# A change to a kernel

A Trainium2 kernel in raw Bass. Each change is traced through the code before it is run; then its result is given, and at the end why.

## The inputs

From the reference program:

~~~python
D_MODEL = 1024
BATCH = 1
SEQ = 512
DEPTH = 1
ATTN_HEADS = 8
ATTN_HEAD_DIM = 64
ATTN_WIDTH = ATTN_HEADS * ATTN_HEAD_DIM
GMLP_GROUPS = 8
GMLP_GROUP_DIM = 64
GMLP_WIDTH = GMLP_GROUPS * GMLP_GROUP_DIM
MIX_WIDTH = ATTN_WIDTH + GMLP_WIDTH
IN_COLS = 3 * ATTN_WIDTH + 2 * GMLP_WIDTH
Q_BLOCK = 128
GMLP_CHUNK = 128
PEER_HEADS = 8
PEER_N_KEYS = 128
PEER_N_EXPERTS = PEER_N_KEYS * PEER_N_KEYS
PEER_QUERY_DIM = 256
PEER_HALF = PEER_QUERY_DIM // 2
PEER_TOPK = 16
PEER_TOKEN_BLOCK = 128
PLE_DIM = 256
LN_EPS = 1e-5
DEEPNORM_ALPHA = (2.0 * DEPTH) ** 0.25
DEEPNORM_BETA = (8.0 * DEPTH) ** -0.25
kernel_name = "hybrid_sb_attn_gmlp_peer_deepnorm"
_drawn_inputs = setup_inputs
def setup_inputs(seed: int = 0) -> dict:
    key = jax.random.key(seed)
    ks = jax.random.split(key, 24)
    f32 = jnp.float32
    n = lambda k, shape, s: jax.random.normal(k, shape, f32) * s
    L = DEPTH
    return {
        "x": n(ks[0], (BATCH, SEQ, D_MODEL), 1.0),
        "p": n(ks[1], (DEPTH, BATCH, SEQ, PLE_DIM), 1.0),
        "w_in": n(ks[2], (L, D_MODEL, IN_COLS), D_MODEL ** -0.5),
        "attn_out_g": 1.0 + n(ks[3], (L, ATTN_WIDTH), 0.05),
        "gmlp_vn_g": 1.0 + n(ks[4], (L, GMLP_WIDTH), 0.05),
        "gmlp_vn_b": n(ks[5], (L, GMLP_WIDTH), 0.02),
        "gmlp_ws": n(ks[6], (L, GMLP_GROUPS, GMLP_CHUNK, GMLP_CHUNK), GMLP_CHUNK ** -0.5),
        "gmlp_bs": 1.0 + n(ks[7], (L, GMLP_GROUPS, GMLP_CHUNK), 0.1),
        "gmlp_out_g": 1.0 + n(ks[8], (L, GMLP_WIDTH), 0.05),
        "w_out": n(ks[9], (L, MIX_WIDTH, D_MODEL), MIX_WIDTH ** -0.5 * DEEPNORM_BETA),
        "ln1_g": 1.0 + n(ks[10], (L, D_MODEL), 0.05),
        "ln1_b": n(ks[11], (L, D_MODEL), 0.02),
        "peer_wq": n(ks[12], (L, D_MODEL, PEER_HEADS * PEER_QUERY_DIM), D_MODEL ** -0.5),
        "peer_subkeys": n(ks[13], (L, PEER_HEADS, 2, PEER_N_KEYS, PEER_HALF), PEER_HALF ** -0.5),
        "peer_u": n(ks[14], (L, PEER_N_EXPERTS, D_MODEL), D_MODEL ** -0.5),
        "peer_v": n(ks[15], (L, PEER_N_EXPERTS, D_MODEL), DEEPNORM_BETA),
        "ln2_g": 1.0 + n(ks[16], (L, D_MODEL), 0.05),
        "ln2_b": n(ks[17], (L, D_MODEL), 0.02),
        "ple_wproj": n(ks[18], (L, PLE_DIM, D_MODEL), PLE_DIM ** -0.5 * DEEPNORM_BETA),
        "ple_wgate": n(ks[19], (L, D_MODEL, D_MODEL), D_MODEL ** -0.5),
        "ple_bgate": n(ks[20], (L, D_MODEL), 0.02),
        "ln3_g": 1.0 + n(ks[21], (L, D_MODEL), 0.05),
        "ln3_b": n(ks[22], (L, D_MODEL), 0.02),
    }
def setup_inputs(seed=0):
    import zlib
    import numpy as np
    out = dict(_drawn_inputs(seed))
    spreads = {}
    factors = {'gmlp_vn_b': 3.793, 'ln2_b': 2.969, 'ple_bgate': 29.207, 'ln3_b': 2.835}
    for name, (base, spread) in spreads.items():
        noise = np.random.default_rng([zlib.crc32(name.encode()), seed]).standard_normal(out[name].shape)
        drawn = base * np.exp(spread * noise) if base else spread * noise
        out[name] = __import__('jax').numpy.asarray(drawn.astype(out[name].dtype))
    for name, factor in factors.items():
        out[name] = (out[name] * factor).astype(out[name].dtype)
    return out
~~~

## The kernel

This version passes the check below. Parts that the changes do not touch are left out, as marked.

~~~python
import math
from contextlib import ExitStack
import numpy as np
import concourse.bass as bass
from concourse import mybir
FP32 = mybir.dt.float32
U32 = mybir.dt.uint32
I32 = mybir.dt.int32
ALU = mybir.AluOpType
ACT = mybir.ActivationFunctionType
AX = mybir.AxisListType
P = 128
D = 1024
S = 512
NT = S // P
KD = D // P
AH, DH = 8, 64
AW = AH * DH
G = 8
WB = AW // P
PH, TOPK, NKEY = 8, 16, 128
QD = 256
# ... lines 23 to 32 left out
HALF = D // 2
REST = S - P
# ... lines 35 to 44 stand in the diff
for _u in range(NU):
    RUN.append(0 if _u == 0 else RUN[-1] + (UNITS[_u][0] != UNITS[_u - 1][0]))
NR = RUN[-1] + 1
# ... lines 48 to 70 stand in the diff
           (19, 20), (21, 22), (23, 24), (25, 27), (28, 29), (30, 32), (33, 35))
NP = len(PIECES)
# ... lines 73 to 77 left out
BATCHES = ([(0, range(8)), (1, range(4)), (1, range(4, 8))]
# ... lines 79 to 85 left out
OUT_PARTS = {
    1: dict(p1=1, p2=3, p3=6, p4=7, rms=1, a1=4, a2=5,
            s0=8, a3=9, a4=9, s1=9, mv=11, n0=13, n1=14),
    2: dict(p1=1, p2=2, p3=3, p4=10, rms=1, a1=4, a2=6,
            s0=7, a3=7, a4=14, s1=14, mv=14, n0=15, n1=19),
# ... lines 91 to 97 stand in the diff
    return 5 if m == 0 else 2
def av_bank(m):
    return 1 if m == 0 else 4
def piece_of(t, i):
    return NP + 7 * (t - 1) + i
# ... lines 103 to 106 left out
        self.sem, self.n = sem, 0
    def inc(self, instruction, by=1):
        instruction.then_inc(self.sem, by)
        self.n += by
def build(nc, a, out):
    ctx = ExitStack()
    with ctx:
        def sb(name, shape, dt=FP32):
            return ctx.enter_context(nc.sbuf_tensor(name, shape, dt))
        def sem(name):
            return ctx.enter_context(nc.semaphore(name))
        ident = sb("ident", [P, P])
        neg_tri = sb("neg_tri", [P, P])
        neg_one = sb("neg_one", [P, P])
        neg_mask = sb("neg_mask", [P, P])
# ... lines 122 to 124 left out
        arena = sb("arena", [P, 50688])
# ... lines 126 to 144 left out
        qs = sb("qs", [P, QD])
# ... lines 146 to 164 left out
        at = [0]
        def take(n):
            at[0] += n
            return arena[:, at[0] - n:at[0]]
        ring = take(RING * 2 * D)
        w_k, w_q, w_v, w_gu = take(4096), take(4096), take(4096), take(4096)
        w_late = arena[:, at[0] - 8192:at[0]]
        subk = take(PH * 2 * NKEY)
# ... lines 173 to 179 stand in the diff
        gv_flat = take(3 * AW)
        vn_g, vn_b = take(AW), take(AW)
        ln1_g, ln1_b = take(D), take(D)
        rows = ring.rearrange("p (r n) -> p r n", r=RING)
        late_sum = rows[:, LATE % RING, PART:2 * D]
# ... lines 185 to 200 left out
        fix0T = cands[0:2, 0:P]
        pre_rows = cands[0:2, P:3 * P]
# ... lines 203 to 209 stand in the diff
        w_outG = w_gu.rearrange("p (c n) -> p c n", c=WB)
        kT = kT_flat.rearrange("p (b s) -> p b s", b=WB)
        v_tok = v_flat.rearrange("p (t c) -> p t c", t=NT)
        wsT = v_flat[:, AW:AW + G * P].rearrange("p (g t) -> p g t", g=G)
        bs_b = v_flat[:, AW + G * P:].rearrange("p (b t) -> p b t", b=WB)
        xT_0 = x1T_0.rearrange("p (k n) -> p k n", k=KD)
# ... lines 216 to 239 stand in the diff
        psf = ps[:, :, :].rearrange("p b n -> p (b n)")
        def pair(b):
            return psf[:, b * 512:b * 512 + D]
# ... lines 243 to 261 left out
        subk0_in = sem("subk0_in")
        wout0_in = [sem(f"wout0_in{i}") for i in range(5)]
# ... lines 264 to 270 stand in the diff
        l_masked = sem("l_masked")
        a_masked = sem("a_masked")
# ... lines 273 to 282 left out
        z_done = sem("z_done")
# ... lines 284 to 287 left out
        av_done = sem("av_done")
        attn_sq = sem("attn_sq")
        attn_kept = sem("attn_kept")
        gm_ready = sem("gm_ready")
        gm_sq = sem("gm_sq")
# ... lines 293 to 305 left out
        x_scaled = sem("x_scaled")
# ... lines 307 to 318 left out
        piece_done = sem("piece_done")
        piece_taken = [sem("piece_taken0"), sem("piece_taken1")]
        dve_at = sem("dve_at")
        act_at = sem("act_at")
        q_done = sem("q_done")
        qs_ready = sem("qs_ready")
        score_done = sem("score_done")
        score_used = sem("score_used")
# ... lines 327 to 339 left out
        run_added = sem("run_added")
# ... lines 341 to 343 left out
        cols_kept = sem("cols_kept")
        sums_done = sem("sums_done")
# ... lines 346 to 348 left out
        mean_spread = sem("mean_spread")
        bias_spread = sem("bias_spread")
# ... lines 351 to 356 stand in the diff
        embedding_done = sem("embedding_done")
        gate_ready = sem("gate_ready")
# ... lines 359 to 365 left out
        def _(sp):
# ... lines 367 to 371 left out
            def load_gv():
                sp.dma_start(ring[:, 12288:12288 + AW * GV_RING], a["w_gv"][:, 0:AW * GV_RING]).then_inc(wgv_in[0], 16)
# ... lines 374 to 388 left out
            sp.dma_start(rows0[0:KD, :], a["ln1_g"][0, :].rearrange("(k n) -> k n", k=KD)).then_inc(small_in, 16)
            sp.dma_start(rows0[KD:2 * KD, :], a["ln1_b"][0, :].rearrange("(k n) -> k n", k=KD)).then_inc(small_in, 16)
            sp.dma_start(rows0[2 * KD:, :], a["gmlp_bs"][0]).then_inc(small_in, 16)
            sp.dma_start(wsT, a["wsT"][:, :, :]).then_inc(ws_in, 16)
            sp.dma_start(vn_g, a["gmlp_vn_g"][0, :].partition_broadcast(P)).then_inc(vn_in, 16)
            sp.dma_start(vn_b, a["gmlp_vn_b"][0, :].partition_broadcast(P)).then_inc(vn_in, 16)
            for j in range(2):
                part = slice(j * 2048, (j + 1) * 2048)
                sp.dma_start(w_v[:, part], a["w_v"][:, part]).then_inc(wv_in[j], 16)
# ... lines 398 to 404 stand in the diff
            sp.dma_start(ln1_g, a["ln1_g"][0, :].partition_broadcast(P)).then_inc(ln1_in, 16)
            sp.dma_start(ln1_b, a["ln1_b"][0, :].partition_broadcast(P)).then_inc(ln1_in, 16)
            sp.dma_start(xT, a["xT"][:, :, P:S]).then_inc(xT_in, 16)
            sp.dma_start(subk[:, 2 * NKEY:], a["subk"][:, 2 * NKEY:]).then_inc(subk_in, 16)
            for half in range(2):
                sp.dma_start(bs_b[half * DH:(half + 1) * DH, :, :],
                             a["gmlp_bs"][0].rearrange("(b h) t -> h b t", h=2)[half]
# ... lines 412 to 429 stand in the diff
                    sp.dma_start(out[0, t * P:(t + 1) * P, j * HALF:(j + 1) * HALF],
                                 x2[t][:, j * HALF:(j + 1) * HALF]).then_inc(out_done, 16)
            for u in range(1, 6):
                load_wq(u)
            sp.wait_ge(piece_done, 13)
            sp.dma_start(w_outG, a["w_out"][:, 4:8, :]).then_inc(wout_in[1], 16)
# ... lines 436 to 453 stand in the diff
                store(TAILS[i], i)
            sp.wait_ge(out_done, 2 * 16 * NT)
        @block.gpsimd
        def _(pool):
            nc.gpsimd.memset(ident[:, :], 0.0).then_inc(const_ready, 1)
            nc.gpsimd.memset(neg_tri[:, :], -1.0).then_inc(const_ready, 1)
            nc.gpsimd.memset(neg_one[:, :], -1.0).then_inc(const_ready, 1)
            nc.gpsimd.memset(neg_mask[:, :], MASKED).then_inc(const_ready, 1)
# ... lines 462 to 507 left out
        def _(pe):
            mm = nc.tensor.matmul
# ... lines 510 to 641 left out
            def sum_squares(bank, squares, c):
                for b in range(WB):
                    i = mm(ps[:, bank, c:c + 1], squares[:, b, :], ones[:, :], start=(b == 0), stop=(b == WB - 1))
                return i
# ... lines 646 to 659 left out
            def x_transposes(t, j):
                if j == 0:
                    pe.wait_ge(attn_kept, X_AFTER[t] + 1)
                else:
                    pe.wait_ge(x_scaled, 2 * t)
# ... lines 665 to 679 stand in the diff
                               x1T[t][:, k, :], start=(k == 0), stop=(k == KD - 1))
# ... lines 681 to 689 stand in the diff
            for _ in range(2):
                mm(blocks(7), neg_one[:, :], neg_one[:, :].unsqueeze(1).to_broadcast([P, WB, P]), start=True, stop=True,
                   skip_group_check=True)
            pe.wait_ge(const_ready, 9)
            for j in range(2):
                pe.wait_ge(x0_in[j], 16)
                transposes(5 + j, x1_0, j).then_inc(x0_tr, 1)
# ... lines 697 to 701 left out
            project_0(0, w_k, wk_in, KD // 2, KD).then_inc(proj_done, 1)
            project_0(1, w_q, wqp_in, 0, KD).then_inc(proj_done, 1)
# ... lines 704 to 743 left out
            for c in range(WB):
                if c != 1:
                    pe.wait_ge(wout0_in[(2, 2, 3, 4)[c]], 16)
                for j in range(2):
                    i = mm(ps[:, 5 + j, :], gmT[0][:, c, :], w_out0[:, 4 + c, j * HALF:(j + 1) * HALF],
                           start=False, stop=(c == WB - 1), skip_group_check=True)
                    if c == WB - 1:
                        i.then_inc(out0_done, 1)
# ... lines 752 to 758 stand in the diff
                    for k in range(4 * j, 4 * j + 4):
                        if half == 0:
                            pe.wait_ge(pre_kept, k + 1)
                        i = mm(ps[:, 5 + half, 0:P + 2], wq[0][k][:, half * P:(half + 1) * P], pre_T[:, k, :],
                               start=(k == 0), stop=(k == KD - 1), skip_group_check=True)
                    if j == 1:
                        i.then_inc(query0_done if half == 0 else q_done, 1)
# ... lines 766 to 776 left out
            for half in range(2):
                pe.wait_ge(pre_rows_kept, half + 1)
                mm(ps[:, half, 0:NKEY], fix0T, pre_rows[:, half * NKEY:(half + 1) * NKEY], start=False, stop=True,
                   skip_group_check=True).then_inc(half0_done if half == 0 else score_done, 1)
# ... lines 781 to 787 left out
            for j in range(2):
                pe.wait_ge(x1_ready, j + 1)
                transposes(5 + j, x1_0, j).then_inc(x1T0_tr, 1)
            project_gv(2, x_cols(1), GV_RING, KD).then_inc(proj_done, 1)
            def piece_half(p, half):
# ... lines 793 to 802 left out
                if half == 1:
                    i.then_inc(piece_done, 1)
            def out_piece(t, i):
                p = piece_of(t, i)
                bank = piece_bank(p)
                wait_taken(p - 2)
                if i == 0:
# ... lines 810 to 816 stand in the diff
                        pe.wait_ge(wout_in[1], 16)
                    project_half(bank, gmT[t], w_outG, i // 2).then_inc(piece_done, 1)
                elif i in (2, 4):
# ... lines 820 to 822 left out
                    project_half(bank, attnT[t], w_outA, i // 2 - 1).then_inc(piece_done, 1)
# ... lines 824 to 846 stand in the diff
                if k0 == KD - 2:
                    mm(ps[0:2, 4 + j, :], iota16[0:1, 0:2], b_gate[0:1, j * HALF:(j + 1) * HALF],
                       start=False, stop=True, skip_group_check=True).then_inc(sums_done, 1)
            def y_transposes(i):
                t = TAILS[i]
                if i == 0:
# ... lines 853 to 858 stand in the diff
            def gate_product(i, c0, c1, k0, k1, bank, place=0):
                t = TAILS[i]
# ... lines 861 to 865 left out
                if k1 == KD:
                    m.then_inc(gate_done, 1)
            def spread_mean():
                pe.wait_ge(sums_kept, 1)
                pe.wait_ge(picks_ready, 2)
                for j in range(2):
                    k = mm(ps[:, 4 + j, :], picks[:, 0, :], sum_rows[:, j * HALF:(j + 1) * HALF], start=True, stop=True)
                k.then_inc(mean_spread, 1)
# ... lines 874 to 886 stand in the diff
                    for half in range(2):
                        if step == HALF_AT[p][half]:
                            piece_half(p, half)
                for t in range(1, NT):
# ... lines 891 to 900 left out
                for t in range(1, NT):
# ... lines 902 to 908 left out
                            out_piece(t, i)
# ... lines 910 to 918 stand in the diff
                    if step == SUMS_AT + k:
                        weight_sums(k // 4, k % 4 * 2)
                if step == SPREAD_SUMS_AT:
# ... lines 922 to 945 left out
            def combine(u, c):
                r = RUN[u]
                first = c == 0 and (u == 0 or RUN[u - 1] != r)
                last = c == TOPK - 1 and u == RUN_END[r]
# ... lines 950 to 966 left out
            for u in range(NU):
                for c in range(TOPK):
                    combine(u, c)
                    if u == 0 and c == 0:
                        query(1)
                    if u == 0 and c == 1:
                        pe.wait_ge(subk_in, 16)
                        key_scores(1)
# ... lines 975 to 982 stand in the diff
                        background(u * NG + c // 2)
            last = NT - 1
            quarters = [(c * QD, (c + 1) * QD, (6, 7, run_bank(NR - 1), run_bank(NR - 1) + 1)[c]) for c in range(4)]
            pe.wait_ge(ple_used, 2 * last)
            pe.wait_ge(score_used, NU)
            pe.wait_ge(run_added, NR + 1)
            for c, (c0, c1, bank) in enumerate(quarters):
                if c == 1:
                    transposes(4, acc[last], 0).then_inc(y_tr, 1)
                    pe.wait_ge(late_added, TOPK - LATE)
                    transposes(5, late_sum, 0).then_inc(last_summed, 1)
                if c == 2:
                    pe.wait_ge(run_added, NR + 2)
                    transposes(5, acc[last], 1).then_inc(y_tr, 1)
# ... lines 997 to 1000 left out
        def _(act):
            fn = nc.scalar.activation
# ... lines 1003 to 1010 left out
            def log_terms(m):
# ... lines 1012 to 1015 left out
                fn(e[:, :, 0:w], e[:, :, 0:w], ACT.Exp, scale=-1.0).then_inc(act_at, 1)
                act.wait_ge(act_at, 2 * m + 2)
                fn(e[:, :, 0:w], e[:, :, 0:w], ACT.Ln, bias=1.0).then_inc(log_ready, 1)
            def exp_args(m):
# ... lines 1020 to 1023 left out
                fn(e[:, :, 0:w], ps[:, z_bank(m):z_bank(m) + 2, 0:w], ACT.Exp).then_inc(a_ready, 1)
            def square_attn(m):
# ... lines 1026 to 1028 left out
                act.wait_ge(av_done, m + 1)
                if m in (3, 7):
                    act.wait_ge(piece_done, piece_of(t - 1, 0) + 1)
                fn(asq[:, p0:p0 + np_, :], blocks(av_bank(m))[:, 0:np_, :], ACT.Square).then_inc(attn_sq, 1)
            def square_gm(t):
# ... lines 1034 to 1040 stand in the diff
            def scale_x(t, j):
                act.wait_ge(x_tr, 2 * (t - 1) + j + 1)
                fn(x1[t][:, 4 * j:4 * j + 4, :], blocks(4), ACT.Copy, scale=ALPHA).then_inc(x_scaled, 1)
            def keep_gv(t):
# ... lines 1045 to 1053 stand in the diff
                fn(expv[:, i, :], best[:, i, :], ACT.Exp, bias=negmax[:, i:i + 1],
                   accum_out=esum[:, i:i + 1]).then_inc(exp_ready, 1)
            def keep_x1T(t, j):
                dst = x1T[t][:, 4 * j:4 * j + 4, :]
                if t == 0:
                    act.wait_ge(x1T0_tr, j + 1)
                    fn(dst, blocks(5 + j), ACT.Copy).then_inc(x1T_ready, 1)
                else:
                    p = piece_of(t, 5 + j)
                    act.wait_ge(piece_done, p + 1)
                    if t == 1 and j == 0:
                        act.wait_ge(gm_ready, NT)
                    fn(dst, blocks(piece_bank(p)), ACT.Copy).then_inc(piece_taken[p % 2], 1)
            act.preload_act_table_set("natural_log_exp_and_others")
            act.wait_ge(x0_tr, 1)
            fn(xT_0[:, 0:WB, :], blocks(5), ACT.Copy).then_inc(xT0_kept[0], 1)
            act.wait_ge(proj_done, 2)
            fn(q_tok0, ps[:, 1, :], ACT.Copy, scale=QSCALE).then_inc(q0_tok, 1)
            act.wait_ge(q0_tr, 1)
            fn(q_0, blocks(4), ACT.Copy).then_inc(q0_kept, 1)
# ... lines 1074 to 1088 left out
            for k in range(KD):
                act.wait_ge(pre_tr, k // 4 + 1)
                fn(pre_T[:, k, 0:P], ps[:, (4, 7)[k // 4], k % 4 * P:(k % 4 + 1) * P], ACT.Copy,
                   scale=ln1_cols[:, k:k + 1]).then_inc(pre_kept, 1)
            for half in range(2):
                act.wait_ge(q_done if half else query0_done, 1)
                fn(pre_q[:, half, :], ps[:, 5 + half, 0:P + 2], ACT.Copy).then_inc(pre_q_kept, 1)
                if half == 0:
                    act.wait_ge(pre_rows_done, 1)
                    fn(pre_rows[:, 0:NKEY], ps[0:2, 2, 0:NKEY], ACT.Copy).then_inc(pre_rows_kept, 1)
            act.wait_ge(fix0_tr, 1)
            fn(fix0T, ps[0:2, 4, 0:P], ACT.Copy).then_inc(fix0_kept, 1)
            act.wait_ge(pre_rows_done, 2)
            fn(pre_rows[:, NKEY:2 * NKEY], ps[0:2, 2, NKEY:2 * NKEY], ACT.Copy).then_inc(pre_rows_kept, 1)
# ... lines 1103 to 1106 left out
            def keep_piece(p):
                kind, b = PIECES[p]
                act.wait_ge(piece_done, p + 1)
                src = ps[:, piece_bank(p), 0:REST].rearrange("p (t n) -> p t n", t=3)
                if kind == "q":
# ... lines 1112 to 1120 stand in the diff
            def keep_bias(j):
                act.wait_ge(bias_spread, j + 1)
                fn(gate_bias[:, j * HALF:(j + 1) * HALF], ps[:, 6, :], ACT.Copy).then_inc(bias_kept, 1)
            def keep_columns():
                act.wait_ge(cols_done, 1)
                fn(gcols[:, :, :], ps[:, 6, 0:2 * KD].rearrange("p (i k) -> p k i", i=2), ACT.Copy).then_inc(cols_kept, 1)
            def gate_sigmoid(i, n, c0, c1):
                act.wait_ge(gate_arg, 2 * i + n + 1)
                fn(gate[:, c0:c1], gate[:, c0:c1], ACT.Sigmoid).then_inc(gate_ready, 1)
            def activate(u, g):
# ... lines 1131 to 1136 left out
                fn(gel[:, i, cols], hid[:, i, cols], ACT.Gelu).then_inc(gel_ready, 1)
# ... lines 1138 to 1145 left out
                if ends:
                    c = cols.stop
                    act.wait_ge(dots_done, NU * TOPK)
                    fn(gel[:, i, c:c + 1], hid[:, i, c:c + 1], ACT.Gelu).then_inc(gel_ready, 1)
                    act.wait_ge(gel_ready, NU * NG + 1)
                    fn(actv[:, i, c:c + 1], gel[:, i, c:c + 1], ACT.Copy, scale=gates[:, i, c:c + 1])\
                        .then_inc(actv_ready, 1)
            def background(step):
# ... lines 1154 to 1165 left out
                        if step == out_step(t, f"n{j}") + 2:
                            keep_x1T(t, j)
# ... lines 1168 to 1176 stand in the diff
                    keep_sums()
                for j in range(2):
                    if step == SPREAD_SUMS_AT + 3 + 4 * j:
                        keep_bias(j)
                for i in range(NT - 1):
# ... lines 1182 to 1198 left out
            for u in range(NU):
                for g in range(NG):
                    activate(u, g)
                    if u == 0 and g < NT - 1:
# ... lines 1203 to 1210 stand in the diff
                act.wait_ge(last_var, i + 1)
                fn(rtmp[:, 0:1], var_e[:, 0:1], ACT.Sqrt).then_inc(last_root, 1)
# ... lines 1213 to 1217 left out
        def _(dve):
# ... lines 1219 to 1510 left out
            def add_run(r):
                t = RUN_TILE[r]
                dve.wait_ge(slot_free, (RUN_END[r] + 1) * TOPK)
                if RUN_TILE.index(t) == r:
                    v.scalar_tensor_tensor(out=acc[t], in0=x1T_flat[t], scalar=ALPHA, in1=pair(run_bank(r)),
                                           op0=ALU.mult, op1=ALU.add).then_inc(run_added, 1)
                else:
                    v.tensor_tensor(acc[t], pair(run_bank(r)), acc[t], ALU.add).then_inc(run_added, 1)
            def add_half(j, bank):
                half = acc[NT - 1][:, j * HALF:(j + 1) * HALF]
                v.tensor_tensor(half, ps[:, bank, :], half, ALU.add).then_inc(run_added, 1)
            def add_late(c):
# ... lines 1523 to 1525 left out
                dve.wait_ge(actv_ready, (NU - 1) * TOPK + c + 1)
                if c == LATE:
                    v.tensor_scalar(r, r, weight, None, ALU.mult).then_inc(late_added, 1)
                else:
                    dve.wait_ge(late_added, c - LATE)
                    v.scalar_tensor_tensor(out=late_sum, in0=r, scalar=weight, in1=late_sum, op0=ALU.mult, op1=ALU.add)\
# ... lines 1532 to 1538 stand in the diff
            def pick_rows():
                for i, factor in enumerate((1.0 / D, -1.0)):
                    v.tensor_scalar(picks[:, i, :], neg_one[0:2, :], ident[0:2, i:i + 1], factor, ALU.mult, ALU.mult)\
# ... lines 1542 to 1547 left out
            def gate_args(i, n, c0, c1, bank):
                dve.wait_ge(gate_done, 2 * i + n + 1)
                v.scalar_tensor_tensor(out=gate[:, c0:c1], in0=ps[:, bank, 0:c1 - c0], scalar=rstd[:, 0:1],
                                       in1=gate_bias[:, c0:c1], op0=ALU.mult, op1=ALU.add).then_inc(gate_arg, 1)
# ... lines 1552 to 1559 left out
            def add_embedding(i, n, c0, c1, bank, place, chunk):
                part = gate[:, c0:c1]
                dst = x2[TAILS[i]][:, c0:c1]
# ... lines 1563 to 1571 left out
            def background(at_step):
# ... lines 1573 to 1617 left out
                for i in range(NT - 1):
# ... lines 1619 to 1627 left out
                    if at_step == b + GATE_ARG:
                        gate_args(i, 0, 0, HALF, 6)
                        gate_args(i, 1, HALF, D, 4)
                    if at_step == b + ADD_0:
                        add_embedding(i, 0, 0, HALF, 5, 0, 0)
                    if at_step == b + ADD_1:
                        add_embedding(i, 1, HALF, D, 6, 0, 1)
# ... lines 1635 to 1640 stand in the diff
                for g in range(NG):
                    if u == 1 and g == 0:
                        norm_gates(1)
# ... lines 1644 to 1650 stand in the diff
                        if g in (first, first + 1):
# ... lines 1652 to 1660 left out
                    if u == NU - 1 and g == 6:
                        dve.wait_ge(slot_free, (NU - 1) * TOPK + LATE)
                        add_half(1, run_bank(NR - 1) + 1)
                    background(u * NG + g)
            last = NT - 1
            free = 2 - run_bank(NR - 1)
            c, i = TOPK - 1, (NU - 1) % 4
            dve.wait_ge(gel_ready, NU * NG + 1)
# ... lines 1669 to 1734 left out
~~~

## The check

Each version is built for the chip and then run in the instruction-level simulator with its race detector on. The run must end, and the outputs must be finite and agree with the reference within bounds. A version can fail by a data race, a semaphore race, a deadlock, NaN or inf, wrong values, a read of memory that it has not written, or a refusal by the build. The simulator fills memory that was never written with NaN and refuses most reads of bytes that still belong to an earlier tile.

## Change 1, to the kernel above

~~~diff
--- before.py
+++ after.py
@@ -35,10 +35,11 @@
 LATE = TOPK - 5
 GV_RING = 5
 PART = D + HALF
-UNITS = ([(0, h, 0) for h in range(PH)]
-         + [(1, 7, 0), (1, 6, 0), (1, 5, 0), (1, 4, 0), (2, 4, 0), (2, 3, 0), (1, 3, 0), (1, 2, 0)]
-         + [(2, 2, 0), (3, 2, 0), (3, 1, 0), (2, 1, 0), (1, 1, 0), (1, 0, 0), (2, 0, 0), (3, 0, 0)]
-         + [(3, 7, 0), (2, 7, 0), (2, 5, 0), (2, 6, 1), (3, 5, 0), (3, 6, 1), (3, 4, 0), (3, 3, 1)])
+A, G_, H, K, V = range(5)
+UNITS = ([(0, h, A) for h in range(PH - 1)] + [(0, 7, G_)]
+         + [(1, 7, G_), (1, 6, A), (1, 5, A), (1, 4, H), (2, 4, H), (2, 5, A), (2, 7, G_), (1, 3, K)]
+         + [(1, 2, V), (3, 3, K), (3, 4, H), (3, 5, A), (1, 0, H), (1, 1, A), (2, 1, A), (2, 0, H)]
+         + [(2, 3, K), (2, 2, V), (2, 6, A), (3, 2, V), (3, 6, A), (3, 7, G_), (3, 0, H), (3, 1, A)])
 NU = len(UNITS)
 assert sorted((t, h) for t, h, _ in UNITS) == [(t, h) for t in range(NT) for h in range(PH)]
 RUN = []
@@ -48,23 +49,28 @@
 RUN_TILE = [UNITS[RUN.index(r)][0] for r in range(NR)]
 RUN_END = [NU - 1 - RUN[::-1].index(r) for r in range(NR)]
 TAILS = (0, 1, 2, 3)
-TAIL_AT = {0: 155, 1: 187, 2: 227}
+TAIL_AT = {0: 155, 1: 187, 2: 219}
 Y_STATS, GATE_1, EMBED_0, GATE_ARG, Y_RESCALE = 2, 8, 11, 12, 10
 Y_VAR = {0: 3, 1: 4, 2: 3}
 ADD_0, EMBED_1, ADD_1 = 18, 17, 20
 LAST_VAR = {0: 26, 1: 26, 2: 22}
-assert RUN_END[NR - 1 - RUN_TILE[::-1].index(1)] == 21 and RUN_END[NR - 1 - RUN_TILE[::-1].index(2)] == 27
+assert RUN_END[NR - 1 - RUN_TILE[::-1].index(1)] == 21 and RUN_END[NR - 1 - RUN_TILE[::-1].index(2)] == 26
 def run_bank(r):
     return 2 if r >= 3 and r % 2 else 0
+EARLY = {24: (15, 14), 29: (16, 2), 23: (18, 14), 30: (19, 2), 31: (20, 14)}
+QUERIES = sorted(range(1, NU), key=lambda u: EARLY.get(u, (u - 2, 10)))
+Q_NO = {u: i + 1 for i, u in enumerate(QUERIES)}
+def kept_early(u, c):
+    return [v for v in EARLY if EARLY[v] == (u, c)]
 def wq_load(u):
-    n, held = 0, None
-    fresh = False
-    for t, h, b in UNITS[:u + 1]:
-        fresh = False
-        if b == UNITS[u][2]:
-            if h != held:
-                n, held, fresh = n + 1, h, True
-    return fresh, n
+    n, held, last, before, fresh = 0, None, None, None, False
+    for v in [0] + QUERIES[:Q_NO[u]]:
+        if UNITS[v][2] == UNITS[u][2]:
+            fresh = UNITS[v][1] != held
+            if fresh:
+                n, held, before = n + 1, UNITS[v][1], last
+            last = v
+    return fresh, n, before
 PIECES = (("k", 0), ("k", 1), ("q", 0), ("q", 1), ("k", 2), ("v", 1), ("k", 3), ("q", 2), ("q", 3),
           ("gu", 0), ("gu", 1), ("gu", 2), ("gu", 3), ("v", 2), ("v", 3))
 HALF_AT = ((2, 3), (4, 5), (6, 7), (8, 9), (10, 11), (12, 13), (14, 15), (16, 17),
@@ -91,7 +97,8 @@
     3: dict(p1=2, p2=5, p3=6, p4=7, rms=5, a1=6, a2=7,
             s0=8, a3=9, a4=9, s1=11, mv=12, n0=13, n1=19),
 }
-SPREAD_AT, COLUMNS_AT, PICK_AT, SUMS_AT, SPREAD_SUMS_AT, SCALE_AT = 120, 130, 131, 133, 143, 147
+COLUMNS_AT, PICK_AT, SUMS_AT, SPREAD_SUMS_AT, SCALE_AT = 130, 131, 133, 143, 147
+SPREAD_AT = (134, 136, 138, 140, 168, 170, 172, 174)
 def out_step(t, part):
     return OUT_AT[t] + OUT_PARTS[t][part]
 def z_bank(m):
@@ -173,7 +180,6 @@
         wq_a = take(KD * QD)
         x1_0 = take(D)
         x1T_0 = take(D)
-        wq_b = w_k.rearrange("p (i n) -> p i n", i=2)[:, :, 0:D]
         kT_flat = take(WB * S)
         v_flat = take(NT * AW)
         xT_flat = take(KD * REST)
@@ -203,7 +209,7 @@
         q_rest = w_k[:, 0:1536].rearrange("p (t b n) -> p t b n", t=3, b=WB)
         gu_rest = w_k[:, 1536:3072].rearrange("p (t b n) -> p t b n", t=3, b=WB)
         asq = w_k[:, 3072:3584].rearrange("p (b n) -> p b n", b=WB)
-        gsq = w_k[:, 3584:4096].rearrange("p (b n) -> p b n", b=WB)
+        gsq = [f.rearrange("p (b n) -> p b n", b=WB) for f in (w_k[:, 3584:4096], w_k[:, 3584:4096], w_q[:, 0:512])]
         e_buf = [w_q[:, 2048 * i:2048 * i + 1024].rearrange("p (i n) -> p i n", i=2) for i in range(2)]
         l_buf = [w_q[:, 2048 * i + 1024:2048 * i + 2048].rearrange("p (i n) -> p i n", i=2) for i in range(2)]
         w_outA = w_v.rearrange("p (c n) -> p c n", c=WB)
@@ -216,24 +222,27 @@
         xT = xT_flat.rearrange("p (k n) -> p k n", k=KD)
         gv = [gv_0] + [gv_flat[:, (t - 1) * AW:t * AW] for t in range(1, NT)]
         x1 = [x1_0.rearrange("p (k n) -> p k n", k=KD)] + [xT[:, :, (t - 1) * P:t * P] for t in range(1, NT)]
-        x1T_flat = [x1T_0, gv_flat[:, 0:D], arena[:, at[0] - 3 * D:at[0] - 2 * D], w_q[:, 0:D]]
+        x1T_flat = [x1T_0, gv_flat[:, 0:D], w_k[:, 0:D], w_q[:, 0:D]]
         x1T = [f.rearrange("p (k n) -> p k n", k=KD) for f in x1T_flat]
-        acc = [x1_0, w_k[:, 0:D], w_k[:, D:2 * D], w_k[:, 3 * D:4 * D]]
+        acc = [x1_0, w_q[:, D:2 * D], w_q[:, 3 * D:4 * D], w_k[:, 3 * D:4 * D]]
         x2 = x1T_flat
         gate_bias = ln1_g
         picks = ln1_g[0:2, D - 2 * P:D].rearrange("p (i n) -> p i n", i=2)
         gain_rows = ln1_g[0:2 * KD, 0:P]
         w_gate = w_late.rearrange("p (k n) -> p k n", k=KD)
-        w_proj = w_q[:, D:3 * D].rearrange("p (k n) -> p k n", k=2)
-        gate = w_q[:, 3 * D:4 * D]
+        w_proj = (w_q[:, 2 * D:3 * D], w_k[:, D:2 * D])
+        gate = arena[:, at[0] - 3 * D:at[0] - 2 * D]
         sum_rows = gate[0:2, :]
         ln2_g, ln2_b = kT_flat[:, 0:D], kT_flat[:, D:2 * D]
-        ln3_g, ln3_b = v_flat[:, 0:D], v_flat[:, D:2 * D]
-        b_gate = w_k[:, 2 * D:3 * D]
+        ln3_g, ln3_b = w_k[:, 2 * D:3 * D], x1_0
+        b_gate = w_q[:, 2 * D:3 * D]
         pT = ln1_b.rearrange("p (k s) -> p k s", k=2)
         gains = (ln2_g, ln2_b, ln3_g, ln3_b)
-        wq = [[wq_a[:, k * QD:(k + 1) * QD] for k in range(KD)],
-              [wq_b[:, k // 4, k % 4 * QD:(k % 4 + 1) * QD] for k in range(KD)]]
+        wq_homes = [(wq_a,), (gate, gv_flat[:, D:D + AW], w_k[:, 1536:2048]),
+                    (x1T_0, w_k[:, 2048:2560], w_k[:, 3584:4096]), (kT_flat,), (v_flat,)]
+        wq = [[home[:, i:i + QD] for home in homes for i in range(0, home.shape[-1], QD)] for homes in wq_homes]
+        early_q = {29: gv_flat[:, D:D + QD], 23: subk[:, 4 * QD:5 * QD], 30: subk[:, 5 * QD:6 * QD],
+                   31: gv_flat[:, D + QD:D + 2 * QD]}
         attnT = [q_0] + [q_rest[:, t - 1, :, :] for t in range(1, NT)]
         gmT = [gmT_0] + [gu_rest[:, t - 1, :, :] for t in range(1, NT)]
         ps = ctx.enter_context(nc.psum_tensor("ps", [P, 8, 512], FP32))
@@ -264,7 +273,7 @@
         wout_in = [sem("wout_in0"), sem("wout_in1")]
         ln1_in = sem("ln1_in")
         subk_in = sem("subk_in")
-        wq_in = [sem("wq_in0"), sem("wq_in1")]
+        wq_in = [sem(f"wq_in{b}") for b in range(5)]
         tail_in = sem("tail_in")
         const_ready = sem("const_ready")
         ws_masked = sem("ws_masked")
@@ -351,6 +360,9 @@
         bias_kept = sem("bias_kept")
         gate_arg = sem("gate_arg")
         gain_in = sem("gain_in")
+        ln2_in = sem("ln2_in")
+        ln3_in = sem("ln3_in")
+        proj_in = sem("proj_in")
         gain_spread = sem("gain_spread")
         gain_kept = sem("gain_kept")
         gate_done = sem("gate_done")
@@ -398,7 +410,7 @@
             load_parts(w_gu, "w_gu", wgu_in)
             sp.dma_start(gA[:, :], a["gA"][:, :]).then_inc(gain_cols_in, 16)
             sp.dma_start(gG[:, :], a["gG"][:, :]).then_inc(gain_cols_in, 16)
-            sp.dma_start(wq_a.rearrange("p (k n) -> p k n", k=KD), a["wq"][0]).then_inc(wq_in[0], 16)
+            sp.dma_start(wq_a.rearrange("p (k n) -> p k n", k=KD), a["wq"][0]).then_inc(wq_in[A], 16)
             sp.dma_start(subk[:, 0:2 * NKEY], a["subk"][:, 0:2 * NKEY]).then_inc(subk0_in, 16)
             for i, (c0, c1) in enumerate(WOUT_PARTS):
                 sp.dma_start(w_out0[:, c0:c1, :], a["w_out"][:, c0:c1, :]).then_inc(wout0_in[i], 16)
@@ -412,18 +424,27 @@
                              .partition_broadcast(DH)).then_inc(bs_in, 16)
             def load_wq(u):
                 b = UNITS[u][2]
-                if not wq_load(u)[0]:
+                fresh, n, before = wq_load(u)
+                if not fresh:
                     return
-                before = [v for v in range(u) if UNITS[v][2] == b]
-                if before:
-                    sp.wait_ge(q_done, before[-1] + 1)
-                else:
-                    sp.wait_ge(gate_done, 2 * TAILS.index(1) + 2)
-                h = UNITS[u][1]
-                if b == 0:
-                    sp.dma_start(wq_a.rearrange("p (k n) -> p k n", k=KD), a["wq"][h]).then_inc(wq_in[b], 16)
-                else:
-                    sp.dma_start(wq_b, a["wq"][h].rearrange("p (i k) n -> p i (k n)", i=2)).then_inc(wq_in[b], 16)
+                if before is not None:
+                    sp.wait_ge(q_done, Q_NO[before] + 1 if before else 1)
+                elif b == G_:
+                    sp.wait_ge(gm_ready, NT)
+                    sp.wait_ge(piece_done, piece_of(1, 3) + 1)
+                elif b == H:
+                    sp.wait_ge(run_added, 1)
+                    sp.wait_ge(piece_done, piece_of(2, 3) + 1)
+                elif b == K:
+                    sp.wait_ge(z_done, len(BATCHES))
+                elif b == V:
+                    sp.wait_ge(av_done, len(BATCHES))
+                c = 0
+                for home in wq_homes[b]:
+                    n = home.shape[-1]
+                    sp.dma_start(home, a["wq"][UNITS[u][1]].rearrange("p k n -> p (k n)")[:, c:c + n])\
+                        .then_inc(wq_in[b], 16)
+                    c += n
             def store(t, i):
                 for j in range(2):
                     sp.wait_ge(out_ready, 2 * i + j + 1)
@@ -436,18 +457,31 @@
             load_wq(6)
             sp.wait_ge(piece_done, NP)
             sp.dma_start(w_outA, a["w_out"][:, 0:4, :]).then_inc(wout_in[0], 16)
-            for u in range(7, 16):
+            for u in range(7, 17):
                 load_wq(u)
             for p in (piece_of(NT - 1, 5), piece_of(NT - 1, 6)):
                 sp.wait_ge(piece_taken[p % 2], p // 2 + 1)
-            for dst, name in zip(gains + (b_gate,), ("ln2_g", "ln2_b", "ln3_g", "ln3_b", "ple_bgate")):
-                sp.dma_start(dst[0:1, :], a[name][:, :]).then_inc(gain_in, 16)
+            sp.dma_start(b_gate[0:1, :], a["ple_bgate"][:, :]).then_inc(gain_in, 16)
             for i, name in enumerate(("ln2_g", "ln2_b")):
                 sp.dma_start(gain_rows[i * KD:(i + 1) * KD, :], a[name][0, :].rearrange("(k n) -> k n", k=KD))\
                     .then_inc(gain_in, 16)
-            for dst, src in ((w_gate, a["w_gate"][:, :, :]), (w_proj, a["w_proj"][:, :, :]), (pT, a["pT"][:, :, :])):
+            for dst, src in ((w_gate, a["w_gate"][:, :, :]), (pT, a["pT"][:, :, :])):
                 sp.dma_start(dst, src).then_inc(tail_in, 16)
-            for u in range(16, NU):
+            sp.wait_ge(q_done, Q_NO[24] + 1)
+            for dst, name in ((ln2_g, "ln2_g"), (ln2_b, "ln2_b")):
+                sp.dma_start(dst[0:1, :], a[name][:, :]).then_inc(ln2_in, 16)
+            for u in range(17, 21):
+                load_wq(u)
+            sp.wait_ge(sums_done, 2)
+            sp.wait_ge(q_done, Q_NO[29] + 1)
+            for k in range(2):
+                sp.dma_start(w_proj[k], a["w_proj"][:, k, :]).then_inc(proj_in, 16)
+            load_wq(21)
+            sp.wait_ge(q_done, Q_NO[30] + 1)
+            sp.wait_ge(gate_done, 2)
+            for dst, name in ((ln3_g, "ln3_g"), (ln3_b, "ln3_b")):
+                sp.dma_start(dst[0:1, :], a[name][:, :]).then_inc(ln3_in, 16)
+            for u in QUERIES[Q_NO[21]:]:
                 load_wq(u)
             sp.wait_ge(late_in[TOPK - LATE - 1], 16)
             for i in range(NT):
@@ -665,15 +699,16 @@
                 block_transposes(4, x1[t], j).then_inc(x_tr, 1)
             def query(u):
                 t, h, b = UNITS[u]
-                pe.wait_ge(wq_in[b], 16 * wq_load(u)[1])
-                pe.wait_ge(score_used, u)
+                pe.wait_ge(wq_in[b], 16 * len(wq_homes[b]) * wq_load(u)[1])
+                if u not in EARLY:
+                    pe.wait_ge(score_used, u)
                 if t == 0:
                     pe.wait_ge(x1T_ready, 2)
                 else:
                     wait_taken(piece_of(t, 5))
                     wait_taken(piece_of(t, 6))
                 if u > 1:
-                    pe.wait_ge(qs_ready, u - 1)
+                    pe.wait_ge(qs_ready, Q_NO[u] - 1)
                 for half in range(2):
                     for k in range(KD):
                         i = mm(ps[:, 7, half * P:(half + 1) * P], wq[b][k][:, half * P:(half + 1) * P],
@@ -681,9 +716,13 @@
                 i.then_inc(q_done, 1)
             def key_scores(u):
                 h = UNITS[u][1]
-                pe.wait_ge(qs_ready, u)
+                pe.wait_ge(qs_ready, Q_NO[u])
+                if u in EARLY:
+                    pe.wait_ge(score_used, u)
+                kept = early_q.get(u, qs)
+                q = (neg_tri[:, :], neg_mask[:, :]) if u == 24 else (kept[:, 0:P], kept[:, P:QD])
                 for half in range(2):
-                    i = mm(ps[:, 7, QD + half * P:QD + (half + 1) * P], qs[:, half * P:(half + 1) * P],
+                    i = mm(ps[:, 7, QD + half * P:QD + (half + 1) * P], q[half],
                            subk[:, (h * 2 + half) * NKEY:(h * 2 + half + 1) * NKEY], start=True, stop=True)
                 i.then_inc(score_done, 1)
             pe.wait_ge(const_ready, 3)
@@ -752,7 +791,7 @@
             for j in range(2):
                 pe.wait_ge(pre_ready, j + 1)
                 transposes((4, 7)[j], x1_0, j).then_inc(pre_tr, 1)
-            pe.wait_ge(wq_in[0], 16)
+            pe.wait_ge(wq_in[A], 16)
             pe.wait_ge(pre_cols_ready, 1)
             for j in range(2):
                 for half in range(2):
@@ -810,7 +849,7 @@
                     pe.wait_ge(attn_sq, TILE_LAST[t] + 1)
                     sum_squares(bank, asq, 0)
                     pe.wait_ge(gm_sq, t + 1)
-                    sum_squares(bank, gsq, 1).then_inc(piece_done, 1)
+                    sum_squares(bank, gsq[t - 1], 1).then_inc(piece_done, 1)
                 elif i in (1, 3):
                     if i == 1:
                         pe.wait_ge(gm_kept, t + 1)
@@ -824,23 +863,25 @@
                 else:
                     pe.wait_ge(x1_ready, 2 * t + i - 4)
                     block_transposes(bank, x1[t], i - 5).then_inc(piece_done, 1)
-            def spread_gain(i):
-                if i == 0:
-                    pe.wait_ge(gain_in, 16 * (len(gains) + 3))
-                    pe.wait_ge(x_scaled, 2 * NT - 1)
+            def spread_gain(n):
+                if n == 0:
+                    pe.wait_ge(ln2_in, 16 * 2)
+                    pe.wait_ge(cols_kept, 1)
+                elif n == 4:
+                    pe.wait_ge(ln3_in, 16 * 2)
+                    pe.wait_ge(gate_arg, 2)
                 else:
-                    pe.wait_ge(gain_kept, i)
-                for j in range(2):
-                    k = mm(ps[:, 4 + j, :], neg_one[0:1, :], gains[i][0:1, j * HALF:(j + 1) * HALF],
-                           start=True, stop=True)
-                k.then_inc(gain_spread, 1)
+                    pe.wait_ge(gain_kept, n)
+                mm(ps[:, 6 if n < 4 else 4, :], neg_one[0:1, :], gains[n // 2][0:1, n % 2 * HALF:(n % 2 + 1) * HALF],
+                   start=True, stop=True).then_inc(gain_spread, 1)
             def gain_columns():
-                pe.wait_ge(gain_kept, len(gains))
+                pe.wait_ge(gain_in, 16 * 3)
                 nc.tensor.transpose(ps[:, 6, 0:2 * KD], gain_rows, ident[0:2 * KD, 0:2 * KD]).then_inc(cols_done, 1)
             def weight_sums(j, k0):
                 if k0 == 0 and j == 0:
-                    pe.wait_ge(tail_in, 16 * 3)
+                    pe.wait_ge(tail_in, 16 * 2)
                     pe.wait_ge(cols_kept, 1)
+                    pe.wait_ge(x_scaled, 2 * NT - 1)
                 for k in range(k0, k0 + 2):
                     mm(ps[0:2, 4 + j, :], gcols[:, k, :], w_gate[:, k, j * HALF:(j + 1) * HALF],
                        start=(k == 0), stop=False, skip_group_check=True)
@@ -853,6 +894,7 @@
                     pe.wait_ge(gate_scaled, KD)
                 else:
                     pe.wait_ge(ple_used, 2 * i)
+                    pe.wait_ge(gain_kept, 2 * len(gains))
                 pe.wait_ge(run_added, NR - RUN_TILE[::-1].index(t))
                 for j in range(2):
                     transposes(4 + j, acc[t], j).then_inc(y_tr, 1)
@@ -874,13 +916,17 @@
             def spread_bias(j):
                 if j:
                     pe.wait_ge(bias_kept, 1)
+                else:
+                    pe.wait_ge(gain_kept, 4)
                 mm(ps[:, 6, :], picks[:, 1, :], sum_rows[:, j * HALF:(j + 1) * HALF], start=True, stop=True)\
                     .then_inc(bias_spread, 1)
             def embedding_product(i, j, bank):
                 t = TAILS[i]
+                if i == 0 and j == 0:
+                    pe.wait_ge(proj_in, 16 * 2)
                 for k in range(2):
                     m = mm(ps[:, bank, :], pT[:, k, t * P:(t + 1) * P],
-                           w_proj[:, k, j * HALF:(j + 1) * HALF], start=(k == 0), stop=(k == 1))
+                           w_proj[k][:, j * HALF:(j + 1) * HALF], start=(k == 0), stop=(k == 1))
                 m.then_inc(embedding_done, 1)
             def background(step):
                 for p in range(NP):
@@ -910,9 +956,8 @@
                     for j in range(2):
                         if step == out_step(t, f"n{j}"):
                             out_piece(t, 5 + j)
-                for i in range(len(gains)):
-                    if step == SPREAD_AT + 2 * i:
-                        spread_gain(i)
+                if step in SPREAD_AT:
+                    spread_gain(SPREAD_AT.index(step))
                 if step == COLUMNS_AT:
                     gain_columns()
                 for k in range(KD):
@@ -975,8 +1020,10 @@
                     if u == 0 and c in (1, 3):
                         t = 2 + c // 2
                         project_gv(1 + t, x_cols(t), GV_RING, KD).then_inc(proj_done, 1)
-                    if c == 10 and u + 2 < NU:
+                    if c == 10 and u + 2 < NU and u + 2 not in EARLY:
                         query(u + 2)
+                    for e in kept_early(u, c):
+                        query(e)
                     if c == 12 and u + 2 < NU:
                         key_scores(u + 2)
                     if c % 2:
@@ -1034,7 +1081,7 @@
                 act.wait_ge(gm_ready, t + 1)
                 if t >= 2:
                     act.wait_ge(piece_done, piece_of(t - 1, 0) + 1)
-                fn(gsq, gmT[t], ACT.Square).then_inc(gm_sq, 1)
+                fn(gsq[t - 1], gmT[t], ACT.Square).then_inc(gm_sq, 1)
             def scale_x0():
                 act.wait_ge(x0_tr, 2)
                 fn(x1_0, x1_0, ACT.Copy, scale=ALPHA).then_inc(x_scaled, 1)
@@ -1045,9 +1092,15 @@
                 act.wait_ge(proj_done, 3 if t == 0 else 5 + t)
                 fn(gv[t], ps[:, 2 if t == 0 else 1 + t, :], ACT.Gelu).then_inc(gv_kept, 1)
             def keep_query(u):
-                act.wait_ge(q_done, u + 1)
-                act.wait_ge(score_done, u)
-                fn(qs[:, :], ps[:, 7, 0:QD], ACT.Copy).then_inc(qs_ready, 1)
+                act.wait_ge(q_done, Q_NO[u] + 1)
+                if u not in EARLY:
+                    act.wait_ge(score_done, u)
+                    fn(qs[:, :], ps[:, 7, 0:QD], ACT.Copy).then_inc(qs_ready, 1)
+                elif u == 24:
+                    fn(neg_tri[:, :], ps[:, 7, 0:P], ACT.Copy)
+                    fn(neg_mask[:, :], ps[:, 7, P:QD], ACT.Copy).then_inc(qs_ready, 1)
+                else:
+                    fn(early_q[u], ps[:, 7, 0:QD], ACT.Copy).then_inc(qs_ready, 1)
             def gate_exp(u):
                 i = u % 4
                 act.wait_ge(ids_ready, u + 3)
@@ -1112,9 +1165,10 @@
                     fn(q_rest[:, :, b, :], src, ACT.Copy, scale=QSCALE).then_inc(piece_taken[p % 2], 1)
                 else:
                     fn(gu_rest[:, :, b, :], src, ACT.Gelu).then_inc(piece_taken[p % 2], 1)
-            def keep_gain(i):
-                act.wait_ge(gain_spread, i + 1)
-                fn(gains[i], pair(4), ACT.Copy, scale=-1.0).then_inc(gain_kept, 1)
+            def keep_gain(n):
+                act.wait_ge(gain_spread, n + 1)
+                fn(gains[n // 2][:, n % 2 * HALF:(n % 2 + 1) * HALF], ps[:, 6 if n < 4 else 4, :], ACT.Copy, scale=-1.0)\
+                    .then_inc(gain_kept, 1)
             def keep_sums():
                 act.wait_ge(sums_done, 2)
                 fn(sum_rows, pair(4)[0:2, :], ACT.Copy).then_inc(sums_kept, 1)
@@ -1168,9 +1222,8 @@
                 for m in range(1, len(BATCHES)):
                     if step == Z_AT[m] + TO_ABS:
                         sizes(m)
-                for i in range(len(gains)):
-                    if step == SPREAD_AT + 2 + 2 * i:
-                        keep_gain(i)
+                if step - 1 in SPREAD_AT:
+                    keep_gain(SPREAD_AT.index(step - 1))
                 if step == COLUMNS_AT + 2:
                     keep_columns()
                 if step == SUMS_AT + KD + 1:
@@ -1203,8 +1256,10 @@
                         keep_gv(g + 1)
                     if u == 0 and g == 0:
                         keep_query(1)
-                    if g == 6 and u + 2 < NU:
+                    if g == 6 and u + 2 < NU and u + 2 not in EARLY:
                         keep_query(u + 2)
+                    for e in kept_early(*((u, 2 * g - 2) if g else (u - 1, TOPK - 2))):
+                        keep_query(e)
                     background(u * NG + g)
             for i in range(2):
                 act.preload_act_table_set("sqrt_and_others")
@@ -1532,7 +1587,7 @@
                         .then_inc(late_added, 1)
             def y_stats(i):
                 if i == 0:
-                    dve.wait_ge(gain_kept, len(gains))
+                    dve.wait_ge(gain_kept, 4)
                 for j in range(2):
                     dve.wait_ge(y_tr, 2 * i + j + 1)
                     half_stats(ps[:, 4 + j, :], j)
@@ -1635,6 +1690,8 @@
                     b += LAST_VAR[TAILS[i]]
                     if at_step == b:
                         mean_var()
+                    if at_step == b + 1 and i == 0:
+                        dve.wait_ge(gain_kept, 2 * len(gains))
                     if at_step in (b + 1, b + 2):
                         normed_half(x2[TAILS[i]], ln3_g, ln3_b, at_step - b - 1, out_ready)
             for u in range(NU):
@@ -1644,7 +1701,7 @@
                     dots(u, g)
                     if u == 0 and g == 0:
                         norm_gates(0)
-                    if u and RUN[u] != RUN[u - 1] and g == (0 if RUN[u] < 3 else 1 if RUN_END[RUN[u - 1]] in (21, 27) else 5):
+                    if u and RUN[u] != RUN[u - 1] and g == (0 if RUN[u] < 3 else 1 if RUN_END[RUN[u - 1]] in (21, 26) else 5):
                         add_run(RUN[u - 1])
                     if u + 1 < NU:
                         first = 0 if u else 2
~~~

### Trace

1. Hunks in order.
- UNITS reordered with five weight homes A, G_, H, K, V; TAIL_AT[2] becomes 219.
- EARLY, QUERIES and Q_NO are new; wq_load follows query order.
- SPREAD_AT becomes eight steps; wq_b goes; gsq becomes a list.
- x1T[2], acc, w_proj, gate, ln3, b_gate and early_q are re-homed in the arena.
- wq_in grows to five; ln2_in, ln3_in and proj_in are new.
- SP load order and waits change.
- query drops score_used for EARLY; key_scores gains it and reads other buffers.
- spread_gain and keep_gain go to bank 6, then bank 4, by halves.
- keep_query writes early buffers; the ACT and DVE schedule is adjusted.

2. Orders by hand. Units 15 to 31: (1,3,K) (1,2,V) (3,3,K) (3,4,H) (3,5,A) (1,0,H) (1,1,A) (2,1,A) (2,0,H) (2,3,K) (2,2,V) (2,6,A) (3,2,V) (3,6,A) (3,7,G) (3,0,H) (3,1,A). Runs end at 7, 11, 14, 16, 19, 21, 26, 31, so NR=8 and the assert on 21 and 26 holds. QUERIES is 1..17, 24, 29, 18, 19, 20, 23, 30, 21, 22, 31, 25, 26, 27, 28. PE calls them in that order: (15,10), (15,14), (16,2), (16,10) and so on. ACT keeps 24 at unit 16 g=0, 29 at g=2, 18 at g=6. Both orders agree with Q_NO, so the q_done and qs_ready counts fit.

3. Do the homes hold 2048 columns? G is 1024+512+512, H is 1024+512+512, kT_flat and v_flat are 2048 each. wq_in[b] waits 16*len(homes)*n, and SP increments once per home. This closes.

4. Can G be overwritten early or late? `gate` is arena[at-3D:at-2D], the bytes of vn_g and vn_b; gm_ready NT frees them and gv[3]. w_k[1536:2048] is gmT[1], freed by piece_of(1,3). Query 8 needs tile 1's n1 at OUT_AT[1]+14 by step 52, so p3 at +6 is by step 44, ahead of query 7 at (5,10). SP does not hang on that piece.

5. H overlaps acc[3] at w_k[3584:4096]. acc[3] is first written by add_run(4) in unit 20, after slot_free 320. Combine (19,15) follows query 30 at (19,2) on PE, and the Trainium skill's matmul page states that matmuls finish in program order. The last H read is finished, so this overlap closes.

6. x1T[2] = w_k[0:1024] covers attnT[1] and attnT[2]. Pieces (2,2) and (2,4) precede pieces 5 and 6, and keep_x1T waits for the latter. This is ordered.

7. Early query buffers. 24 goes to neg_tri and neg_mask after a tile 3 query has run, so tile 3's attention is over. 29 and 31 take parts of G's gv home after G's only remaining query, 29. 23 takes subk head 4, whose last key_scores(18) is at (16,12); 30 takes head 5, last used at (17,12). Each keep waits for a later q_done. For 24, the first ACT copy has no increment and the second has one; ACT is a strict FIFO, and the second copy's completion is taken as covering the first.

8. Tail loads. ln2 goes over kT_flat after query 24, the last K use. w_proj[0] overlays b_gate and waits sums_done 2; w_proj[1] overlays part of G and waits for query 29. ln3_b overlays acc[0] after gate_done 2; ln3_g overlays part of H after query 30. QUERIES[25:] is 22, 31, 25, 26, 27, 28; only 26 needs a fresh load, on A after 31. SP's wait for gate_done 2 lies near step 163 and no earlier query needs a load behind it. No hang.

9. Gains. Bank 6 holds the columns (step 130), the ln2 halves (134 to 140) after cols_kept, then the bias after gain_kept 4. Bank 4 holds the ln3 halves at 168 to 174 after gate_arg 2; the next y_transposes waits gain_kept 8. DVE waits gain_kept 4, and later 8 before ln3. Closed.

10. acc[1] = w_q[1024:2048] lies on l_buf[0], written by DVE in unit 12 g=0, step 96. Is the last reader of l_buf[0] finished? Z_AT and the batch schedule are left out, so this stays open. gsq[2] on e_buf[0] is open likewise.

11. Bank 7. Queries write ps[:, 7, 0:256] and scores lie in ps[:, 7, 256:512]. Before the change, `pe.wait_ge(score_used, u)` stood in front of every query, so DVE had finished unit u-1's scores before PE wrote the bank. Now it is `if u not in EARLY`. PE issues key_scores(17) at (15,12), score_done 18, then query(24) at (15,14). Is DVE finished with scores 17 by then?

12. Query 24's waits: wq_in[K]; wait_taken for tile 2's pieces; qs_ready 17, which is ACT's copy of query 17. None comes from DVE's use of scores 17. Combine (15,14) needs only unit 15's dots and activations, while the printed DVE loop prepares unit u+1 at g 0 and 1 of unit u, so scores 17 are used in unit 16. The 16 matmuls of query 24 are unordered with that read. Query 29 at (16,2) follows dots (16,1), with DVE's second half of that work at the same g. Queries 23, 30 and 31 repeat the pattern with scores 20, 20 or 21, and 22.

13. Bytes are disjoint, columns 0:256 against 256:512, all partitions. The Trainium skill's PSUM page says that a TensorE write and a VectorE access in one bank and quadrant collide even at disjoint columns, and that guarding is by bank. The score_used wait moved into key_scores protects the score bytes only. ACT's keep of the early query is likewise a read of bank 7 beside DVE's read.

14. Weighing: counts, homes and SP order close. The bank 7 overlap is shown by printed lines and holds for all five early queries; l_buf[0] and e_buf[0] are open possibilities of the same kind. The remaining doubt is whether the detector reports a same-bank, disjoint-column overlap. The forecast is a race on PSUM bank 7, with moderate confidence.

Verdict before the run: it fails with a data race (chance of passing: 46 in 100).

### Result

The version failed with a data race.

~~~text
PsumBankConflict: PSUM bank conflict (core 0): DVE READ(ps) and the earlier PE WRITE(ps) both use PSUM bank 7, partitions 0-31, and nothing orders them: the earlier instruction is PE instruction #3066 and engine DVE is only synchronized with PE instructions through #3034.
Prior Instruction I-5879 :  PE Matmult out=[dt.float32@ps_set+3712:[[4096, 128], [1, 128]]] in=[dt.float32@arena_set+17280:[[50688, 128], [1, 128]], dt.float32@arena_set+40832:[[50688, 128], [1, 128]]] start_tensor_calc=False stop_tensor_calc=True tile_size=(128, 128) tile_position=(0, 0)  update:S[q_done]++1
Current Instruction I-13433 : DVE Max wait:S[score_done]>=18 out=[dt.float32@top_set:[[32, 128], [1, 8]]] in=[dt.float32@ps_set+3840:[[4096, 128], [1, 128]]]  update:S[dve_at]++1
~~~

## Trying a fix

Steps 11 to 13 found it. Prior PE I-5879 writes ps at 3712 (bank 7, column 128), reading kT_flat and x1T[2]: query(24). DVE Max, waiting for `score_done` 18, reads scores 17 at column 256. The repair gives all five early queries `score_used` 18, 18, 21, 21, 23.

~~~diff
--- before.py
+++ after.py
@@ -58,5 +58,5 @@
 def run_bank(r):
     return 2 if r >= 3 and r % 2 else 0
-EARLY = {24: (15, 14), 29: (16, 2), 23: (18, 14), 30: (19, 2), 31: (20, 14)}
+EARLY = {24: (16, 0), 29: (16, 2), 23: (19, 0), 30: (19, 2), 31: (21, 0)}
 QUERIES = sorted(range(1, NU), key=lambda u: EARLY.get(u, (u - 2, 10)))
 Q_NO = {u: i + 1 for i, u in enumerate(QUERIES)}
@@ -701,6 +701,5 @@
                 t, h, b = UNITS[u]
                 pe.wait_ge(wq_in[b], 16 * len(wq_homes[b]) * wq_load(u)[1])
-                if u not in EARLY:
-                    pe.wait_ge(score_used, u)
+                pe.wait_ge(score_used, EARLY.get(u, (u - 2, 10))[0] + 2)
                 if t == 0:
                     pe.wait_ge(x1T_ready, 2)
~~~

Each query now follows DVE's reads of every score block issued before it; ordinary queries keep count u. Moving the three column-14 queries to the next unit's column 0 keeps the query order and lets PE's background step and ACT's g=0 work run before the wait on DVE's g=1, which likely avoids a cycle. The buffers at l_buf[0] and e_buf[0], the copy into neg_tri without an increment and the left-out waits remain risks, since this fault may have hidden another. Chance of passing: 66 in 100.

The patched version passed the check.

The run confirms that the patched version, which was not run on a chip, passes with a `score_used` count before every early query, and the fault is cured. It gives up the overlap of early queries with DVE's score reads and issues queries 24, 23 and 31 slightly later. Whether the wait would pass without that move was not tested; the fear of a cycle rested on left-out lines.

## Why change 1 failed

The Trainium skill's PSUM page says that a TensorE write and a VectorE read collide in one bank and quadrant even at disjoint columns, and that a colliding read returns wrong data, so on a chip the scores read could be wrong (not run). Before the change, `pe.wait_ge(score_used, u)` stood in front of every query and held PE until DVE had used all scores issued so far. The change put it under `if u not in EARLY`, so `query(24)` wrote bank 7 while nothing ordered it against DVE's read of scores 17; the same wait in `key_scores` comes only after the early query's writes.

The trace in hindsight. Steps 11 to 13 decided it. Step 12 has one slip, "scores 20, 20 or 21, and 22": query 30 at (19,2) can meet only scores 20, since `key_scores(21)` is issued at (19,12). Step 12's claim about what combine (15,14) needs and the open buffers of step 10 rested on left-out lines, and step 7 assumed that the second ACT copy's completion covers the first. What DVE does under `if g in (first, first + 1):` is left out too, so "shown by printed lines" in step 14 goes too far for all five early queries: the message proves the overlap for query 24 alone. The buffers and the copy stand unchanged in the patched version, so the check accepts them; that settles nothing about a chip. The doubt in step 14, whether disjoint columns are reported, is settled by the message.

To carry over. When a producer is moved earlier and a wait is dropped because its bytes look disjoint, check who else still reads or writes the same PSUM bank and quadrant, since accesses of any two of TensorE, VectorE and ScalarE to one bank and quadrant need an order between them, even at disjoint columns.
